# A change to a kernel

A Trainium2 kernel in raw Bass. Each change is traced through the code before it is run; then its result is given, and at the end why.

## The inputs

From the reference program:

~~~python
D_MODEL = 1024
BATCH = 1
SEQ = 512
DEPTH = 1
GRID_W = 64
CTX_LEN = 256
GLA_HEADS = 4
GLA_DK = 64
GLA_DV = 128
GLA_KEY = GLA_HEADS * GLA_DK
GLA_VAL = GLA_HEADS * GLA_DV
GLA_RANK = 16
GLA_CHUNK = 64
GATE_NORMALIZER = 16.0
POOL_WINDOWS = (2, 4, 8, 16)
POOL_GROUPS = 4
POOL_CH = 128
POOL_WIDTH = POOL_GROUPS * POOL_CH
N_BRANCHES = 2
N_EXPERTS = 16
D_EXPERT = 1024
EC_CAPACITY = 2
EPS = 1e-6
CTX_COLS = (GLA_KEY, GLA_VAL, GLA_RANK, GLA_RANK)
N_CTX_COLS = GLA_KEY + GLA_VAL + 2 * GLA_RANK
ALL_COLS = (N_CTX_COLS, GLA_KEY, GLA_VAL, POOL_WIDTH, N_BRANCHES * D_MODEL)
D_IN = N_CTX_COLS + GLA_KEY + GLA_VAL + POOL_WIDTH + N_BRANCHES * D_MODEL
DEPTH_2 = 2
HEAD_DIM = 64
ROPE_THETA = 10000.0
NORM_EPS = 1e-6
QUERY_BLOCK = 128
N_MEM = 256
SWA_HEADS = 8
SWA_KV_HEADS = 2
SWA_WINDOW = 128
NSA_HEADS = 8
NSA_KV_GROUPS = 2
NSA_CMP_BLOCK = 32
NSA_CMP_STRIDE = 16
NSA_SEL_BLOCK = 64
NSA_N_SEL = 16
NSA_WINDOW = 512
NSA_FORCE_BONUS = 1e4
MLA_HEADS = 8
N_BRANCH = 3
def setup_inputs(seed=0):
    out = dict(first_inputs(seed))
    for name, value in second_inputs(seed + 1).items():
        if name != "x":
            out[name + "_2"] = value
    return out
def setup_inputs(seed=0):
    import zlib
    import numpy as np
    out = dict(_drawn_inputs(seed))
    spreads = {}
    factors = {'ctx': 2.72,
     'c_ctx': 3.761,
     'norm1_g': 6.382,
     'norm2_g': 7.023,
     'b_decay': 6.935,
     'gla_norm_g': 8.0,
     'swa_sinks_2': 5.187,
     'nsa_pe_k_2': 8.0,
     'nsa_pe_v_2': 2.712,
     'mla_q_norm_2': 4.65,
     'mla_kv_norm_2': 2.802,
     'norm_xattn_2': 3.425}
    for name, (base, spread) in spreads.items():
        noise = np.random.default_rng([zlib.crc32(name.encode()), seed]).standard_normal(out[name].shape)
        drawn = base * np.exp(spread * noise) if base else spread * noise
        out[name] = jnp.asarray(drawn.astype(out[name].dtype))
    for name, factor in factors.items():
        out[name] = (out[name] * factor).astype(out[name].dtype)
    return out
~~~

## The kernel

This version passes the check below. Parts that the changes do not touch are left out, as marked.

~~~python
from contextlib import ExitStack
import concourse.bass as bass
from concourse import mybir
import numpy as np
F32 = mybir.dt.float32
I32 = mybir.dt.int32
U32 = mybir.dt.uint32
ALU = mybir.AluOpType
ACT = mybir.ActivationFunctionType
AX = mybir.AxisListType
P = 128
T, D, CTX, MEM = 512, 1024, 256, 256
KD, TT = D // P, T // P
# ... lines 14 to 18 left out
HEADS, HD = 8, 64
# ... lines 20 to 35 left out
def numbered(stages):
    first, n = {}, 0
    for name, count in stages:
        first[name] = n
# ... lines 40 to 47 stand in the diff
    ("rms_mix", 1), ("a_fm", 10), ("v", 4), ("ot0", 4), ("merge0", 16),
    ("kcvc", 2), ("b_fm", 12), ("cmp", 4), ("ot1", 4), ("merge1", 16),
    ("kr", 2), ("lat", 5), ("rms_q", 1), ("rms_kv", 1), ("q_fm", 16), ("k_fm", 8), ("v_mla", 4),
    ("ot2", 4), ("merge2", 16), ("out", 8),
    ("rms_x", 1), ("rms_m", 1), ("xq", 4), ("xk", 4), ("xv", 2), ("ot3", 4), ("xo", 8),
# ... lines 53 to 63 left out
    at, n = {}, 0
    for name, width in parts:
        at[name] = (n, width)
# ... lines 67 to 107 left out
    same = (r[:, None] // CHUNK) == (r[None, :] // CHUNK)
# ... lines 109 to 124 left out
def two_blocks(nc, stream, xT_d, ctxT_d, memT_d, pos_d, cst_d, cs1_d, cse_d, inv_d, pr1_d, pr2_d, out_d):
    ctx = ExitStack()
    with ctx:
        def sb(name, shape, dt=F32):
            return ctx.enter_context(nc.sbuf_tensor(name, shape, dt))
        def sem(name):
            return ctx.enter_context(nc.semaphore(name))
# ... lines 132 to 141 left out
        bank = ctx.enter_context(nc.psum_tensor("bank", [P, 8, 512], F32))
# ... lines 143 to 156 left out
        hc = carve(2048, "p (k t) -> p k t", k=KD)
# ... lines 158 to 162 left out
        vall = carve(3072, "p (m t) -> p m t", m=6)
# ... lines 164 to 170 left out
        decay = carve(48, "p (d c) -> p d c", d=4)
        gT = carve(2048, "p (m t) -> p m t", m=4)
# ... lines 173 to 175 left out
        SS = poolreg.rearrange("p (d c e) -> p d c e", d=4, c=12)
# ... lines 177 to 182 left out
        kdT = yflat[:, 0:3072].rearrange("p (m d c) -> p m d c", m=6, d=4)
# ... lines 184 to 201 left out
        cosT, sinT, cosM, sinM = [carve(T) for _ in range(4)]
        pr2 = carve(N_PR2)
        Q = carve(4096, "p (m t) -> p m t", m=8)
        K = carve(4096, "p (m t) -> p m t", m=8)
# ... lines 206 to 211 left out
        probs = carve(3 * T, "p (b n) -> p b n", b=3)
        probsT = carve(2 * T, "p (b n) -> p b n", b=2)
# ... lines 214 to 220 left out
        nmax, nbias, den, esink, rden, coef = [small[:, i, :] for i in range(6)]
        nsink = carve(8)
# ... lines 223 to 245 left out
        made1, taken1 = sem("made1"), sem("taken1")
        made2, taken2 = sem("made2"), sem("taken2")
# ... lines 248 to 261 left out
        masked = sem("masked")
        intra_done = sem("intra_done")
# ... lines 264 to 269 stand in the diff
        sel_ready, xs_taken = sem("sel_ready"), sem("xs_taken")
        gate_made, up_made, silu_made = sem("gate_made"), sem("up_made"), sem("silu_made")
# ... lines 272 to 276 left out
        scored, biased, exped, cmp_masked = sem("scored"), sem("biased"), sem("exped"), sem("cmp_masked")
# ... lines 278 to 290 left out
            def bank(self, n):
                return bank[:, BANK0 + n % BANKS, :]
            def wait_made(self, eng, n):
                eng.wait_ge(self.made_sem, self.base + n + 1)
            def wait_taken(self, eng, n):
                eng.wait_ge(self.taken_sem, self.base + n + 1)
        def units():
            out = []
            for qt in range(TT):
                for hh in range(HEADS):
                    g, t = hh // 4, hh % 4
# ... lines 302 to 308 stand in the diff
                for branch in range(3):
# ... lines 310 to 316 stand in the diff
                                     v=[vcmp[0:NCMP, :]], vc=64 * g)
                        else:
                            u.update(q=Q[r, 4 + t, P * qt:P * qt + P], k=K[r, branch - 1, 0:P * (qt + 1)],
                                     nk=P * (qt + 1), kind="causal", vc=64 * g,
                                     v=[vtok[:, j, P * branch:P * branch + P] for j in range(qt + 1)])
                        out.append(u)
            for qt in range(TT):
                for hh in range(HEADS):
                    out.append(dict(sec=2, qt=qt, h=hh, q=Q[0:MLA_D, hh, P * qt:P * qt + P],
                                    k=K[0:MLA_D, hh, 0:P * (qt + 1)], nk=P * (qt + 1), scale=MLA_D ** -0.5,
                                    kind="causal", v=[vmla[:, j, P * (hh // 2):P * (hh // 2) + P] for j in range(qt + 1)],
                                    vc=64 * (hh % 2),
                                    sink=None, gate=None, first=True, col=64 * hh, last=hh == HEADS - 1))
            for qt in range(TT):
                for hh in range(4):
                    out.append(dict(sec=3, qt=qt, h=hh, q=Q[:, hh, P * qt:P * qt + P], k=K[:, hh, 0:MEM], nk=MEM,
                                    scale=P ** -0.5, kind="full",
                                    v=[vmla[:, j, P * hh:P * hh + P] for j in range(2)], vc=0,
                                    sink=None, gate=None, first=True, col=P * hh, last=hh == 3))
# ... lines 336 to 341 left out
        N_UNITS = len(UNITS)
# ... lines 343 to 347 left out
        def _(sp):
# ... lines 349 to 357 left out
        @block.tensor
        def _(pe):
# ... lines 360 to 365 stand in the diff
                    if s == self.seen:
                        pe.wait_ge(landed[s % RING], self.rot0 * 16 + 16 * (s // RING + 1))
                        self.seen += 1
                    a = ring[:, s % RING, (self.pos % SLOT) * P:(self.pos % SLOT + n) * P]
# ... lines 370 to 375 stand in the diff
                def finish(self, tiles, slots):
# ... lines 377 to 385 left out
            W = [None]
            N = [None]
            def mm(out, lhsT, rhs, start, stop, loose=False, hold=False):
                ins = pe.matmul(out, lhsT, rhs, start=start, stop=stop, skip_group_check=loose)
                return ins
            def release():
                n = W[0].pending()
                if n:
                    pe.drain().then_inc(slot_read, n)
            def begin(n):
                if n >= BANKS:
                    N[0].wait_taken(pe, n - BANKS)
                return N[0].bank(n)
            def gemm(n, rhs, nk, width=T, m=P):
                b = begin(n)
                for k in range(nk):
                    ins = mm(b[0:m, 0:width], W[0].tile(), rhs(k), k == 0, k == nk - 1)
                ins.then_inc(N[0].made_sem, 1)
                release()
            def gemm_tok(n0, lhs, count, nk, width):
                quads = [W[0].tile(4) for _ in range(nk)]
                for m in range(count):
                    b = begin(n0 + m)
                    for k in range(nk):
                        ins = mm(b[:, 0:width], lhs(k, m), quads[k][:, 0:width], k == 0, k == nk - 1)
                    ins.then_inc(N[0].made_sem, 1)
                release()
# ... lines 413 to 423 left out
            for i in range(3):
# ... lines 425 to 430 left out
                ins.then_inc(made1, 1)
                release()
            for i in range(3):
                N[0].wait_taken(pe, n1("ada", i))
# ... lines 435 to 437 left out
                ins.then_inc(made1, 1)
            rms_sum(n1("rms_x"), 0, KD)
            rms_sum(n1("rms_c"), KD, KD, CTX)
            xh = lambda k: h[:, k, :]
# ... lines 442 to 445 left out
            def gemm2(n):
                ws = [W[0].tile() for _ in range(KD)]
                for i, (src, w) in enumerate(((xh, T), (ch, CTX))):
                    b = begin(n + i)
                    for k in range(KD):
                        ins = mm(b[:, 0:w], ws[k], src(k), k == 0, k == KD - 1)
                    ins.then_inc(made1, 1)
                release()
            gemm2(n1("k", 0))
            gemm2(n1("k", 2))
# ... lines 456 to 465 stand in the diff
                pe.wait_ge(pooled, g + 1)
                mm(b, pr1[:, pwo + P * g:pwo + P * (g + 1)], pT[:, g, :], True, True).then_inc(made1, 1)
            wuo = PR1["wup"][0]
# ... lines 469 to 493 stand in the diff
                hh, m = u // 4, u % 4
                pe.wait_ge(masked, u + 1)
                for dr in range(2):
                    ins = mm(bank[:, hh, P * m:P * (m + 1)], vall[:, 2 + m, P * hh:P * (hh + 1)], pmask[:, u % 2, dr, :],
                             m == 0 and dr == 0, False, loose=True)
# ... lines 499 to 508 left out
            for u in range(17):
                if u < 16:
# ... lines 511 to 513 left out
                    for dr in range(2):
                        d = 2 * dr + hh // 2
                        ins = mm(b[:, P * dr:P * (dr + 1)], km[r, d, P * m:P * (m + 1)], qm[r, d, P * m:P * (m + 1)],
                                 True, True, loose=True)
                    ins.then_inc(made1, 1)
                if u >= 1:
                    intra(u - 1)
            for hh in range(4):
                b = begin(n1("rms_o", hh))
                pe.wait_ge(o_squared, hh + 1)
                mm(b, c_("ones"), osq[:, hh, :], True, True).then_inc(made1, 1)
            pe.wait_ge(o_made, 4)
            def merge(name, b_no, branches, rhs, first):
# ... lines 527 to 533 left out
            N[0].wait_taken(pe, n1("merge", 31))
# ... lines 535 to 539 left out
            for m in range(TT):
                for half in range(2):
# ... lines 542 to 544 left out
                    ins.then_inc(made1, 1)
# ... lines 546 to 602 left out
            for p in range(8):
                for i, src in enumerate((slot, affT)):
                    b = begin(n1("selw", 2 * p + i))
                    mm(b, cse[0:E, so + P * p:so + P * p + P], src, True, True).then_inc(made1, 1)
            N[0].wait_taken(pe, n1("selw", 15))
            for t in range(8):
# ... lines 609 to 611 left out
                ins.then_inc(made1, 1)
            rms_sum(n1("rms_f"), 3 * KD, KD)
            with pe.Fori(0, LAYERS) as l:
# ... lines 615 to 617 left out
                ub = l * N_UNITS
                sq0 = l * SQ_LAYER + SQ_ONE
                def rope(name, n_tiles, rhs, nk, perm, raw, m=P):
                    for i, (what, j) in enumerate(rope_order(n_tiles)):
                        if what == "raw":
                            gemm(no(name, i), rhs, nk)
                        else:
                            b = begin(no(name, i))
                            N[0].wait_taken(pe, no(name, rope_order(n_tiles).index(("raw", j))))
                            mm(b[0:m, :], c_(perm)[0:m, 0:m], raw(j)[0:m], True, True).then_inc(made2, 1)
# ... lines 628 to 670 stand in the diff
                            ins.then_inc(made2, 1)
                    N[0].wait_taken(pe, no(f"ot{sec}", 3))
                def merge(b_no):
# ... lines 674 to 695 left out
                mm(b[:, 0:NCMP], p2("w2k"), cmp1[:, 0, 0:NCMP], True, True).then_inc(made2, 1)
                b = begin(no("cmp", 3))
                mm(b[0:NCMP, 0:P], cmp1[:, 1, 0:NCMP], p2("w2v"), True, True).then_inc(made2, 1)
# ... lines 699 to 704 left out
                mm(b, c_("permM"), lat[:, 5, :], True, True).then_inc(made2, 1)
# ... lines 706 to 744 left out
            for k in range(KD):
                pe.wait_ge(squared, SQ_ONE + LAYERS * SQ_LAYER + k + 1)
                mm(b, c_("ones"), sq[:, k % 2, :], k == 0, k == KD - 1).then_inc(summed, 1)
            pe.drain().then_inc(made1, 1)
        @block.scalar
        def _(act):
# ... lines 751 to 753 left out
            act.dma_start(hc, ctxT_d).then_inc(loaded, 16)
# ... lines 755 to 766 left out
            def inv_root(N, n, slot_, features, width=T):
                N.wait_made(act, n)
                act.activation(rstd[:, slot_, 0:width], N.bank(n)[:, 0:width], ACT.Ln, bias=c_("eps"),
                               scale=1.0 / features).then_inc(N.taken_sem, 1)
# ... lines 771 to 776 left out
            act.activation(c2[:, :, 0:2], p1("c2").rearrange("p (k c) -> p k c", c=2), ACT.Silu).then_inc(c2_ready, 1)
            squares(lambda k: x[:, k, :], KD, 0)
            squares(lambda k: hc[:, k, :], KD, KD, CTX)
# ... lines 780 to 789 stand in the diff
                act.drain()
                act.activation(las[:, 1, :], las[:, 1, :], ACT.Exp, scale=-1.0)
# ... lines 792 to 795 left out
                act.activation(decay[:, d, :], las[:, 0, :].rearrange("p (c t) -> p c t", c=12)[:, :, 63 if d < 2 else 0],
                               ACT.Exp, scale=s)
                act.activation(qe[:, d, :], las[:, 0, CTX:], ACT.Exp, scale=s)
# ... lines 799 to 806 stand in the diff
            N.wait_taken(act, n1("s", 15))
            for hh in range(4):
                n = n1("rms_o", hh)
# ... lines 810 to 812 left out
                act.activation(rstd[:, hh % 2, :], N.bank(n), ACT.Ln, bias=c_("eps"), scale=1.0 / DV
                               ).then_inc(taken1, 1)
                act.drain()
                act.activation(rstd[:, hh % 2, :], rstd[:, hh % 2, :], ACT.Exp, scale=-0.5).then_inc(rstd_o, 1)
# ... lines 817 to 823 left out
            N.wait_taken(act, n1("merge", 31))
# ... lines 825 to 830 left out
            act.activation(aff[:, 1, :, :], aff[:, 0, :, :], ACT.Exp).then_inc(affe, 1)
            with act.Fori(0, E // 2) as pair:
                for half in range(2):
                    act.wait_ge(gate_made, pair * 2 + (half + 1))
                    act.activation(sg[:, half, :], bank[:, half, :], ACT.Silu).then_inc(silu_made, 1)
                for half in range(2):
                    act.wait_ge(a_turned, pair * 2 + (half + 1))
                    act.activation(aT[:, 4 * half:4 * half + 4, :].rearrange("p k c -> p (k c)"),
                                   bank[:, 4 + half, :], ACT.Copy).then_inc(aT_ready, 1)
# ... lines 840 to 845 left out
            with act.Fori(0, LAYERS) as l:
                N = Numbers(LAY, made2, taken2, l * N_LAY)
                no = N.no
                ub = l * N_UNITS
# ... lines 850 to 856 stand in the diff
                            act.wait_ge(biased, ub + n + 1)
                            if s >= 3:
                                act.wait_ge(turned, ub + n - 2)
# ... lines 860 to 883 stand in the diff
                squares(lambda k: x[:, k, :], KD, sq0)
# ... lines 885 to 890 left out
                for i in range(2):
                    N.wait_made(act, no("cmp", i))
                    act.activation(cmp1[:, i, 0:NCMP], N.bank(no("cmp", i))[:, 0:NCMP], ACT.Silu
                                   ).then_inc(taken2, 1)
# ... lines 895 to 921 left out
            act.wait_ge(made1, N_ONE + 1)
            act.activation(rstd[:, 0, :], bank[:, BANK0, :], ACT.Ln, bias=c_("eps"), scale=1.0 / D)
            act.drain()
            act.activation(rstd[:, 0, :], rstd[:, 0, :], ACT.Exp, scale=-0.5).then_inc(rstd_made, 1)
# ... lines 926 to 930 left out
        def _(pool):
# ... lines 932 to 971 left out
        def _(dve):
# ... lines 973 to 975 left out
            def take(N, n, out, src=None, m=P, width=512):
                N.wait_made(dve, n)
                dve.tensor_copy(out, N.bank(n)[0:m, 0:width] if src is None else src).then_inc(N.taken_sem, 1)
# ... lines 979 to 994 left out
            for i in range(3):
                n = n1("adaT", i)
                N.wait_made(dve, n)
                dve.tensor_tensor(mods[:, 16 * i:16 * i + 16, :].rearrange("p (j q) c -> p j q c", j=4),
                                  N.bank(n).rearrange("p (q j r) -> p j q r", q=4, j=4)[:, :, :, 0:2],
                                  p1("ada_b")[:, 16 * i:16 * i + 16].rearrange("p (j q c) -> p j q c", j=4, c=1)
                                  .to_broadcast([P, 4, 4, 2]), ALU.add).then_inc(taken1, 1)
# ... lines 1002 to 1013 left out
            for g in range(4):
# ... lines 1015 to 1017 left out
                dve.tensor_copy(pu[g].rearrange("p (r c) -> p r c", r=ROWS)[:, :, 8:72],
                                N.bank(n1("pool", g)).rearrange("p (r c) -> p r c", r=ROWS)).then_inc(taken1, 1)
                dr().then_inc(pool_in, 1)
            for j in range(2):
                take(N, n1("k", 2 * j), kall[:, j, CTX:])
                take(N, n1("k", 2 * j + 1), kall[:, j, 0:CTX], width=CTX)
            take(N, n1("r"), rbuf[:, CTX:])
            take(N, n1("r", 1), rbuf[:, 0:CTX], width=CTX)
# ... lines 1026 to 1034 stand in the diff
                                  ).then_inc(taken1, 1)
            for d in range(4):
# ... lines 1037 to 1043 stand in the diff
                dr().then_inc(la_in, 1)
                dve.wait_ge(la_log, d + 1)
# ... lines 1046 to 1060 left out
                mid, last = (31, 63) if d < 2 else (32, 0)
# ... lines 1062 to 1066 left out
                pr = d % 2
                dve.tensor_tensor(kd, kd, kall[:, pr, :], ALU.mult).then_inc(kd_made, 1)
# ... lines 1069 to 1076 stand in the diff
                                    ).then_inc(taken1, 1)
            dve.memset(SS[:, :, 0, :], 0.0)
# ... lines 1079 to 1097 stand in the diff
                N.wait_made(dve, n)
                if u >= 2:
                    dve.wait_ge(intra_done, u - 1)
                for d_ in range(2):
# ... lines 1102 to 1105 left out
                dr().then_inc(taken1, 1)
            for hh in range(4):
                dve.wait_ge(rstd_o, hh + 1)
# ... lines 1109 to 1114 stand in the diff
                if not first:
                    dr()
# ... lines 1117 to 1121 left out
                else:
                    dve.tensor_tensor(tmp[:, :], half, N.bank(n), ALU.mult)
                    dr()
                    dve.tensor_tensor(y[:, t, :], y[:, t, :], tmp[:, :], ALU.add).then_inc(N.taken_sem, 2)
# ... lines 1126 to 1128 left out
            for t in range(8):
                n = n1("out", t)
                N.wait_made(dve, n)
                dve.scalar_tensor_tensor(out=x[:, t, :], in0=N.bank(n), scalar=mods[:, 16 + t, 0:1], in1=x[:, t, :],
                                         op0=ALU.mult, op1=ALU.add).then_inc(taken1, 1)
# ... lines 1134 to 1144 left out
            dve.tensor_tensor(aff[:, 0, :, :], lg, stat[:, 0, :].rearrange("p (m o) -> p m o", o=1)
                              .to_broadcast([P, TT, E]), ALU.subtract).then_inc(taken1, 1)
# ... lines 1147 to 1202 left out
            for p in range(8):
# ... lines 1204 to 1206 left out
                dve.tensor_scalar(tmp[:, :], N.bank(a), ce_("cidx"), None, ALU.is_equal).then_inc(taken1, 1)
                dr()
                dve.tensor_tensor(selw[:, p, :], tmp[:, :], N.bank(b), ALU.mult).then_inc(taken1, 1)
            for t in range(8):
                n = n1("scatter", t)
                N.wait_made(dve, n)
                dve.scalar_tensor_tensor(out=x[:, t, :], in0=N.bank(n), scalar=mods[:, 40 + t, 0:1], in1=x[:, t, :],
                                         op0=ALU.mult, op1=ALU.add).then_inc(taken1, 1)
# ... lines 1215 to 1226 left out
            for i, (s_, c_t, f, sg_) in enumerate(((sinT, cosT, "freq", "sign"), (sinM, cosM, "freqM", "signM"))):
# ... lines 1228 to 1241 left out
                dve.tensor_scalar(c_t, c_t, -2.0, 1.0, ALU.mult, ALU.add)
                dr()
            with dve.Fori(0, LAYERS) as l:
                N = Numbers(LAY, made2, taken2, l * N_LAY)
# ... lines 1246 to 1259 stand in the diff
                            dve.tensor_tensor(rope2, N.bank(n), sin_, ALU.mult)
                            dr()
# ... lines 1262 to 1272 stand in the diff
                                if u["kind"] == "window" and nk > P:
                                    dve.tensor_tensor(S[:, 0:P], S[:, 0:P], c_("recent"), ALU.add)
                                dr()
                            if u["kind"] == "cmp":
# ... lines 1277 to 1289 stand in the diff
                                dve.wait_ge(exped, ub + n + 1)
                                dve.scalar_tensor_tensor(out=probs[:, n % 3, 0:nk], in0=probs[:, n % 3, 0:nk], scalar=1.0,
# ... lines 1292 to 1301 stand in the diff
                                dve.tensor_tensor(den[:, c8], den[:, c8], esink[:, c8], ALU.add)
                                dr()
                            if u["kind"] == "cmp":
                                dve.tensor_scalar(den[:, c8], den[:, c8], 1e-30, None, ALU.max)
# ... lines 1306 to 1308 left out
                            if u["first"] and u["h"] == 0 and u["qt"] >= 2:
                                N.wait_made(dve, no(f"ot{sec}", u["qt"] - 2))
                            if u["gate"] is None:
                                ins = dve.tensor_scalar(dst, O, rden[:, c8], None, ALU.mult)
                            else:
                                qt_, gc = u["gate"]
                                gate = sgate[:, qt_, gc:gc + 1]
# ... lines 1316 to 1323 left out
                            if u["last"]:
                                dr().then_inc(tok_done, 1)
                dve.wait_ge(loaded_pr2, l * 16 + 16)
                dve.tensor_scalar(nsink, p2("sinks"), -1.0, None, ALU.mult)
# ... lines 1328 to 1334 stand in the diff
                dve.wait_ge(sgate_made, l + 1)
# ... lines 1336 to 1342 left out
                def blocks(i, name):
                    src = K[:, 2 + i, :]
                    win = bass.AP(tensor=src.tensor, offset=src.offset, ap=[list(src.ap[0]), [1, 32], [16, NCMP]])
                    dve.tensor_tensor(cmpb, win, p2(name).rearrange("p (j o) -> p j o", o=1)
# ... lines 1347 to 1353 stand in the diff
                take(N, no("cmp", 3), vcmp[0:NCMP, :], m=NCMP, width=P)
                attend(1)
                for t in range(8):
                    merge(N, "merge1", t, 2 * t, False, g0 + 8 + t + 1)
# ... lines 1358 to 1364 left out
                dve.tensor_tensor(lat[:, 5, :], rope1[:, 0, :], rope2, ALU.add).then_inc(taken2, 1)
# ... lines 1366 to 1381 left out
                def residual(name):
                    for t in range(8):
                        n = no(name, t)
                        N.wait_made(dve, n)
                        dve.tensor_tensor(x[:, t, :], N.bank(n), x[:, t, :], ALU.add).then_inc(taken2, 1)
# ... lines 1387 to 1413 left out
def weight_stream(w):
    stream = np.zeros((SLOTS, P, SLOT * P), np.float32)
    at = [0]
    def put(block, tiles=1):
# ... lines 1418 to 1425 left out
    def quads(m, k):
# ... lines 1427 to 1429 left out
        at[0] = slots * SLOT
    ada, win = w["ada_w"][0], w["w_in"][0]
# ... lines 1432 to 1457 left out
        for half, name in ((0, "w_gate_e"), (0, "w_up_e"), (1, "w_gate_e"), (1, "w_up_e"),
                           (0, "w_down_e"), (1, "w_down_e")):
# ... lines 1460 to 1462 left out
    for l in range(LAYERS):
# ... lines 1464 to 1469 left out
        def merge(b, name):
# ... lines 1471 to 1493 left out
        for hh in range(HEADS):
            fm(w["mla_w_q_b_2"][l], MLA_D * hh, 3, MLA_D)
        for hh in range(HEADS):
# ... lines 1497 to 1567 left out
~~~

## The check

Each version is built for the chip and then run in the instruction-level simulator with its race detector on. The run must end, and the outputs must be finite and agree with the reference within bounds. A version can fail by a data race, a semaphore race, a deadlock, NaN or inf, wrong values, a read of memory that it has not written, or a refusal by the build. The simulator fills memory that was never written with NaN and refuses most reads of bytes that still belong to an earlier tile.

## Change 1, to the kernel above

~~~diff
--- before.py
+++ after.py
@@ -40,8 +40,8 @@
         n += count
     return first, n
 ONE, N_ONE = numbered([
-    ("ada", 3), ("adaT", 3), ("rms_x", 1), ("rms_c", 1), ("pool", 4), ("k", 4), ("r", 2), ("q", 2), ("v", 6), ("g", 4),
-    ("poolw", 4), ("zk", 16), ("kv", 22), ("s", 16), ("rms_o", 4), ("merge", 32), ("out", 8),
+    ("ada", 3), ("adaT", 3), ("rms_x", 1), ("rms_c", 1), ("pool", 4), ("k", 4), ("r", 2), ("q", 2), ("v", 2),
+    ("poolw", 4), ("zk", 24), ("kv", 11), ("s", 16), ("rms_o", 4), ("merge", 32), ("out", 8),
     ("rms_2", 1), ("h2k", 8), ("logits", 1), ("affT", 1), ("slotT", 1), ("gather", 16), ("selw", 16), ("scatter", 8),
     ("rms_f", 1)])
 LAY, N_LAY = numbered([
@@ -264,6 +264,7 @@
         heads_done = sem("heads_done")
         o_squared = sem("o_squared")
         rstd_o = sem("rstd_o")
+        g_silu = sem("g_silu")
         o_made = sem("o_made")
         affx, affe = sem("affx"), sem("affe")
         aff_made, slot_made = sem("aff_made"), sem("slot_made")
@@ -302,7 +303,7 @@
                     r = slice(64 * g, 64 * g + 64)
                     k0 = max(0, qt - 1)
                     out.append(dict(sec=0, qt=qt, h=hh, q=Q[r, t, P * qt:P * qt + P], k=K[r, 0, P * k0:P * (qt + 1)],
-                                    nk=P * (qt + 1 - k0), scale=HD ** -0.5, kind="window",
+                                    nk=P * (qt + 1 - k0), scale=1.0, kind="window",
                                     v=[vtok[:, j, 0:P] for j in range(k0, qt + 1)], vc=64 * g, sink=hh,
                                     gate=None, first=True, col=64 * hh, last=hh == HEADS - 1))
             for qt in range(TT):
@@ -310,7 +311,7 @@
                     for hh in range(HEADS):
                         g, t = hh // 4, hh % 4
                         r = slice(64 * g, 64 * g + 64)
-                        u = dict(sec=1, qt=qt, h=hh, scale=HD ** -0.5, sink=None, gate=(qt, 3 * hh + branch),
+                        u = dict(sec=1, qt=qt, h=hh, scale=1.0, sink=None, gate=(qt, 3 * hh + branch),
                                  first=branch == 0, col=64 * hh, last=branch == 2 and hh == HEADS - 1)
                         if branch == 0:
                             u.update(q=Q[r, t, P * qt:P * qt + P], k=cmp1[r, 2, 0:NCMP], nk=NCMP, kind="cmp",
@@ -360,6 +361,7 @@
             class Weights:
                 def __init__(self, slots_before):
                     self.rot0, self.pos, self.seen, self.back = slots_before, 0, 0, 0
+                    self.held = False
                 def tile(self, n=1):
                     s = self.pos // SLOT
                     assert (self.pos + n - 1) // SLOT == s
@@ -370,6 +372,8 @@
                     self.pos += n
                     return a
                 def pending(self):
+                    if self.held:
+                        return 0
                     done = self.pos // SLOT - self.back
                     self.back += done
                     return done
@@ -456,10 +460,16 @@
             gemm2(n1("r"))
             gemm(n1("q", 0), xh, KD)
             gemm(n1("q", 1), xh, KD)
-            gemm_tok(n1("v"), lambda k, m: (hc[:, k, P * m:P * m + P] if m < 2 else h[:, k, P * (m - 2):P * (m - 1)]),
-                     6, KD, 512)
-            for g in range(4):
-                gemm(n1("g", g), xh, KD)
+            quads = [W[0].tile(4) for _ in range(KD)]
+            W[0].held = True
+            def values(n, m):
+                b = begin(n)
+                for k in range(KD):
+                    lhs = hc[:, k, P * m:P * m + P] if m < 2 else h[:, k, P * (m - 2):P * (m - 1)]
+                    ins = mm(b, lhs, quads[k], k == 0, k == KD - 1)
+                ins.then_inc(made1, 1)
+            values(n1("v", 0), 0)
+            values(n1("v", 1), 1)
             pwo = PR1["poolw"][0]
             for g in range(4):
                 b = begin(n1("poolw", g))
@@ -469,25 +479,32 @@
             N[0].wait_taken(pe, n1("r", 1))
             for d in range(4):
                 for i, (o, w) in enumerate(((CTX, T), (0, CTX))):
-                    b = begin(n1("zk", 4 * d + i))
+                    b = begin(n1("zk", 6 * d + i))
                     mm(b[:, 0:w], pr1[:, wuo + P * d:wuo + P * (d + 1)], rbuf[:, o:o + w], True, True
                        ).then_inc(made1, 1)
+                values(n1("zk", 6 * d + 2), 2 + d)
+                if d == 3:
+                    W[0].held = False
+                    release()
+                gemm(n1("zk", 6 * d + 3), xh, KD)
                 pe.wait_ge(kd_made, d + 1)
                 for i, (a, b_) in enumerate(((0, 4), (4, 6))):
-                    b = begin(n1("zk", 4 * d + 2 + i))
+                    b = begin(n1("zk", 6 * d + 4 + i))
                     for m in range(a, b_):
                         ins = pe.transpose(b[:, P * (m - a):P * (m - a + 1)], kd[:, P * m:P * (m + 1)], c_("ident"))
                     ins.then_inc(made1, 1)
-            N[0].wait_taken(pe, n1("zk", 15))
+            N[0].wait_taken(pe, n1("zk", 23))
             for i in range(11):
-                for dr in range(2):
-                    b = begin(n1("kv", 2 * i + dr))
-                    c = i if dr == 0 else (3 - i if i < 4 else 15 - i)
+                b = begin(n1("kv", i))
+                for d in range(4):
+                    c = i if d < 2 else (3 - i if i < 4 else 15 - i)
                     r = slice(64 * (c % 2), 64 * (c % 2) + 64)
-                    for pr in range(2):
-                        ins = mm(b[:, 256 * pr:256 * pr + 256], kdT[r, c // 2, 2 * dr + pr, :],
-                                 vall[r, c // 2, 256 * pr:256 * pr + 256], True, True, loose=True)
-                    ins.then_inc(made1, 1)
+                    for half in range(2):
+                        hh = 2 * (d % 2) + half
+                        ins = mm(b[64 * half:64 * half + 64, P * d:P * d + P],
+                                 kdT[r, c // 2, d, 64 * half:64 * half + 64],
+                                 vall[r, c // 2, P * hh:P * hh + P], True, True, loose=True)
+                ins.then_inc(made1, 1)
             pe.wait_ge(gla_ops, 4)
             pe.wait_ge(state_made, 11)
             def intra(u):
@@ -628,43 +645,43 @@
                 def attend(sec):
                     us = SECTION[sec]
                     first = us[0]["n"]
-                    for s in range(len(us) + 3):
+                    for s in range(len(us) + 4):
                         if s < len(us):
                             u = us[s]
                             n = u["n"]
-                            if s >= 2:
-                                pe.wait_ge(exped, ub + n - 1)
-                            mm(bank[:, n % 2, 0:u["nk"]], u["q"], u["k"], True, True).then_inc(scored, 1)
-                        if 1 <= s <= len(us):
-                            u = us[s - 1]
+                            if s >= 3:
+                                pe.wait_ge(exped, ub + n - 2)
+                            mm(bank[:, n % 3, 0:u["nk"]], u["q"], u["k"], True, True).then_inc(scored, 1)
+                        if 2 <= s <= len(us) + 1:
+                            u = us[s - 2]
                             n = u["n"]
                             pe.wait_ge(exped, ub + n + 1)
                             if u["kind"] == "cmp":
                                 pe.wait_ge(cmp_masked, l * N_CMPU + cmp_no[n] + 1)
-                            if s - 1 >= 2:
+                            if s - 2 >= 2:
                                 pe.wait_ge(turned_out, ub + n - 1)
                             for b in range(u["nb"]):
                                 w = min(P, u["nk"] - P * b)
-                                ins = pe.transpose(bank[0:w, 2 + n % 2, P * b:P * b + P],
+                                ins = pe.transpose(bank[0:w, 3 + n % 2, P * b:P * b + P],
                                                    probs[:, n % 3, P * b:P * b + w], c_("ident"))
                             ins.then_inc(turned, 1)
-                        if 2 <= s <= len(us) + 1:
-                            u = us[s - 2]
+                        if 3 <= s <= len(us) + 2:
+                            u = us[s - 3]
                             n = u["n"]
                             pe.wait_ge(turned_out, ub + n + 1)
-                            if s - 2 >= 2:
+                            if s - 3 >= 2:
                                 pe.wait_ge(o_taken, ub + n - 1)
                             for b in range(u["nb"]):
                                 w = min(P, u["nk"] - P * b)
-                                ins = mm(bank[:, 4 + n % 2, 0:P],
+                                ins = mm(bank[:, 5 + n % 2, 0:P],
                                          probsT[0:w, n % 2, P * b:P * b + P], u["v"][b], b == 0, b == u["nb"] - 1)
                             ins.then_inc(pv_made, 1)
-                        if s >= 3 and us[s - 3]["last"]:
-                            qt = us[s - 3]["qt"]
+                        if s >= 4 and us[s - 4]["last"]:
+                            qt = us[s - 4]["qt"]
                             n = no(f"ot{sec}", qt)
-                            if qt >= 2:
-                                N[0].wait_taken(pe, n - 2)
-                            b = bank[:, 6 + qt % 2, :]
+                            if qt >= 1:
+                                N[0].wait_taken(pe, n - 1)
+                            b = bank[:, 7, :]
                             pe.wait_ge(tok_done, l * 16 + 4 * sec + qt + 1)
                             for k in range(4):
                                 ins = pe.transpose(b[:, P * k:P * k + P], otok[:, qt % 2, P * k:P * k + P], c_("ident"))
@@ -780,10 +797,6 @@
             N.wait_taken(act, n1("adaT", 2))
             inv_root(N, n1("rms_x"), 0, D)
             inv_root(N, n1("rms_c"), 1, D, CTX)
-            N.wait_taken(act, n1("v", 5))
-            for g in range(4):
-                N.wait_made(act, n1("g", g))
-                act.activation(gT[:, g, :], N.bank(n1("g", g)), ACT.Silu).then_inc(taken1, 1)
             for d in range(4):
                 act.wait_ge(la_in, d + 1)
                 act.activation(las[:, 1, :], las[:, 0, :], ACT.Abs)
@@ -799,8 +812,11 @@
                 act.activation(qm[:, d, :], las[:, 1, CTX:], ACT.Exp, scale=s)
                 act.activation(km[:, d, :], las[:, 1, CTX:], ACT.Exp, scale=-s)
                 if d >= 1:
-                    N.wait_made(act, n1("zk", 4 * d - 1))
+                    N.wait_made(act, n1("zk", 6 * d - 1))
                 act.activation(kd, las[:, 2, :], ACT.Exp, scale=-s).then_inc(expo_out, 1)
+            for hh in range(4):
+                N.wait_taken(act, n1("zk", 6 * hh + 3))
+                act.activation(gT[:, hh, :], gT[:, hh, :], ACT.Silu).then_inc(g_silu, 1)
             for hh in range(4):
                 act.wait_ge(heads_done, hh + 1)
                 act.activation(osq[:, hh, :], bank[:, hh, :], ACT.Square).then_inc(o_squared, 1)
@@ -850,7 +866,7 @@
                 sq0 = l * SQ_LAYER + SQ_ONE
                 def attend(sec):
                     us = SECTION[sec]
-                    for s in range(len(us) + 3):
+                    for s in range(len(us) + 4):
                         if s < len(us):
                             u = us[s]
                             n = u["n"]
@@ -860,24 +876,24 @@
                             if u["sink"] is not None:
                                 act.activation(esink[:, n % 8:n % 8 + 1], p2("sinks", u["sink"]), ACT.Exp,
                                                bias=nbias[:, n % 8:n % 8 + 1])
-                            act.activation(probs[:, n % 3, 0:u["nk"]], bank[:, n % 2, 0:u["nk"]], ACT.Exp,
+                            act.activation(probs[:, n % 3, 0:u["nk"]], bank[:, n % 3, 0:u["nk"]], ACT.Exp,
                                            bias=nbias[:, n % 8:n % 8 + 1], scale=u["scale"],
                                            accum_out=den[:, n % 8:n % 8 + 1]).then_inc(exped, 1)
-                        if 1 <= s <= len(us):
-                            u = us[s - 1]
+                        if 2 <= s <= len(us) + 1:
+                            u = us[s - 2]
                             n = u["n"]
                             act.wait_ge(turned, ub + n + 1)
-                            if s - 1 >= 2:
+                            if s - 2 >= 2:
                                 act.wait_ge(pv_made, ub + n - 1)
                             w = min(P, u["nk"])
-                            act.activation(probsT[0:w, n % 2, 0:P * u["nb"]], bank[0:w, 2 + n % 2, 0:P * u["nb"]],
+                            act.activation(probsT[0:w, n % 2, 0:P * u["nb"]], bank[0:w, 3 + n % 2, 0:P * u["nb"]],
                                            ACT.Copy).then_inc(turned_out, 1)
-                        if s >= 3 and us[s - 3]["last"]:
-                            qt = us[s - 3]["qt"]
+                        if s >= 4 and us[s - 4]["last"]:
+                            qt = us[s - 4]["qt"]
                             n = no(f"ot{sec}", qt)
                             N.wait_made(act, n)
                             act.activation(OT[:, :, P * qt:P * qt + P],
-                                           bank[:, 6 + qt % 2, :].rearrange("p (k t) -> p k t", k=4), ACT.Copy
+                                           bank[:, 7, :].rearrange("p (k t) -> p k t", k=4), ACT.Copy
                                            ).then_inc(taken2, 1)
                 act.wait_ge(x_made, l * KD + KD)
                 act.dma_start(pr2, pr2_d[bass.ds(l, 1)].rearrange("a p n -> p (a n)")).then_inc(loaded_pr2, 16)
@@ -1026,9 +1042,8 @@
             for j in range(2):
                 N.wait_made(dve, n1("q", j))
                 dve.tensor_scalar(qx[:, j, :], N.bank(n1("q", j)), DKH ** -0.5, None, ALU.mult).then_inc(taken1, 1)
-            for m in range(6):
+            for m in range(2):
                 take(N, n1("v", m), vall[:, m, :])
-            N.wait_taken(dve, n1("g", 3))
             for g in range(4):
                 N.wait_made(dve, n1("poolw", g))
                 dve.tensor_scalar(mixT[:, g, :], N.bank(n1("poolw", g)), p1("pool_scale", g), None, ALU.mult
@@ -1037,7 +1052,7 @@
                 if d >= 1:
                     dve.wait_ge(expo_out, d)
                 for i, (o, w) in enumerate(((CTX, T), (0, CTX))):
-                    n = n1("zk", 4 * d + i)
+                    n = n1("zk", 6 * d + i)
                     N.wait_made(dve, n)
                     dve.tensor_scalar(las[:, 0, o:o + w], N.bank(n)[:, 0:w], p1("b_decay", d), None, ALU.add
                                       ).then_inc(taken1, 1)
@@ -1069,8 +1084,10 @@
                 dve.tensor_tensor(qe[:, d, :], qe[:, d, :], qx[:, pr, :], ALU.mult)
                 dve.tensor_tensor(qm[:, d, :], qm[:, d, :], qx[:, pr, :], ALU.mult)
                 dve.tensor_tensor(km[:, d, :], km[:, d, :], kall[:, pr, CTX:], ALU.mult).then_inc(gla_ops, 1)
+                take(N, n1("zk", 6 * d + 2), vall[:, 2 + d, :])
+                take(N, n1("zk", 6 * d + 3), gT[:, d, :])
                 for i, (a, b_) in enumerate(((0, 4), (4, 6))):
-                    n = n1("zk", 4 * d + 2 + i)
+                    n = n1("zk", 6 * d + 4 + i)
                     N.wait_made(dve, n)
                     dve.tensor_copy(kdT[:, a:b_, d, :],
                                     N.bank(n)[:, 0:P * (b_ - a)].rearrange("p (m c) -> p m c", c=P)
@@ -1079,19 +1096,13 @@
             dve.memset(rbuf, 0.0)
             dr()
             for i in range(11):
-                for d_ in range(2):
-                    n = n1("kv", 2 * i + d_)
-                    N.wait_made(dve, n)
-                    c = i if d_ == 0 else (3 - i if i < 4 else 15 - i)
-                    for pr in range(2):
-                        for half in range(2):
-                            r = slice(64 * half, 64 * half + 64)
-                            d = 2 * d_ + pr
-                            dve.scalar_tensor_tensor(
-                                out=SS[r, d, i + 1, :], in0=SS[r, d, i, :], scalar=decay[r, d, c:c + 1],
-                                in1=N.bank(n)[r, 256 * pr + P * half:256 * pr + P * half + P],
-                                op0=ALU.mult, op1=ALU.add)
-                    dr().then_inc(taken1, 1)
+                n = n1("kv", i)
+                N.wait_made(dve, n)
+                for d in range(4):
+                    c = i if d < 2 else (3 - i if i < 4 else 15 - i)
+                    dve.scalar_tensor_tensor(out=SS[:, d, i + 1, :], in0=SS[:, d, i, :], scalar=decay[:, d, c:c + 1],
+                                             in1=N.bank(n)[:, P * d:P * d + P], op0=ALU.mult, op1=ALU.add)
+                dr().then_inc(taken1, 1)
                 dr().then_inc(state_made, 1)
             for u in range(16):
                 n = n1("s", u)
@@ -1109,6 +1120,7 @@
                 dve.scalar_tensor_tensor(out=oT[:, hh, :], in0=bank[:, hh, :], scalar=p1("gn"), in1=rstd[:, hh % 2, :],
                                          op0=ALU.mult, op1=ALU.mult)
                 dr()
+                dve.wait_ge(g_silu, hh + 1)
                 dve.tensor_tensor(oT[:, hh, :], oT[:, hh, :], gT[:, hh, :], ALU.mult).then_inc(o_made, 1)
             def merge(N, name, t, i, first, gate_no):
                 n = N.no(name, i + 1)
@@ -1246,14 +1258,15 @@
                 no = N.no
                 ub = l * N_UNITS
                 rs = l * R_LAYER + R_ONE
-                def rope(name, n_tiles, raw, out, cos_, sin_):
+                def rope(name, n_tiles, raw, out, cos_, sin_, scaled=0):
                     order = rope_order(n_tiles)
                     for i, (what, j) in enumerate(order):
                         n = no(name, i)
                         dr()
                         N.wait_made(dve, n)
                         if what == "raw":
-                            dve.tensor_copy(raw(j), N.bank(n)).then_inc(taken2, 1)
+                            dve.tensor_scalar(raw(j), N.bank(n), HD ** -0.5 if j < scaled else 1.0, None, ALU.mult
+                                              ).then_inc(taken2, 1)
                             dr()
                             dve.tensor_tensor(rope1[:, j % 2, :], raw(j), cos_, ALU.mult)
                         else:
@@ -1262,11 +1275,11 @@
                             dve.tensor_tensor(out(j), rope1[:, j % 2, :], rope2, ALU.add).then_inc(taken2, 1)
                 def attend(sec):
                     us = SECTION[sec]
-                    for s in range(len(us) + 2):
+                    for s in range(len(us) + 3):
                         if s < len(us):
                             u = us[s]
                             n, nk, c8 = u["n"], u["nk"], slice(u["n"] % 8, u["n"] % 8 + 1)
-                            S = bank[:, n % 2, :]
+                            S = bank[:, n % 3, :]
                             dve.wait_ge(scored, ub + n + 1)
                             if u["kind"] in ("causal", "window"):
                                 dve.tensor_tensor(S[:, nk - P:nk], S[:, nk - P:nk], c_("causal"), ALU.add)
@@ -1277,13 +1290,16 @@
                                 o = NCMP * u["qt"]
                                 dve.tensor_tensor(S[:, 0:nk], S[:, 0:nk], c_("cmp_add")[:, o:o + NCMP], ALU.add)
                                 dr()
-                            dve.tensor_reduce(nmax[:, c8], S[:, 0:nk], AX.X, ALU.max, negate=True)
-                            dr()
-                            if u["sink"] is not None:
-                                dve.tensor_scalar(nbias[:, c8], nmax[:, c8], u["scale"],
-                                                  nsink[:, u["sink"]:u["sink"] + 1], ALU.mult, ALU.min
+                            if u["scale"] == 1.0 and u["sink"] is None:
+                                dve.tensor_reduce(nbias[:, c8], S[:, 0:nk], AX.X, ALU.max, negate=True
                                                   ).then_inc(biased, 1)
                             else:
+                                dve.tensor_reduce(nmax[:, c8], S[:, 0:nk], AX.X, ALU.max, negate=True)
+                                dr()
+                            if u["sink"] is not None:
+                                dve.tensor_tensor(nbias[:, c8], nmax[:, c8], nsink[:, u["sink"]:u["sink"] + 1],
+                                                  ALU.min).then_inc(biased, 1)
+                            elif u["scale"] != 1.0:
                                 dve.tensor_scalar(nbias[:, c8], nmax[:, c8], u["scale"], None, ALU.mult
                                                   ).then_inc(biased, 1)
                             if u["kind"] == "cmp":
@@ -1292,10 +1308,10 @@
                                                          in1=c_("cmp_mul")[:, o:o + NCMP], op0=ALU.mult, op1=ALU.mult)
                                 dr().then_inc(cmp_masked, 1)
                                 dve.tensor_reduce(den[:, c8], probs[:, n % 3, 0:nk], AX.X, ALU.add)
-                        if s >= 2:
-                            u = us[s - 2]
+                        if s >= 3:
+                            u = us[s - 3]
                             n, c8 = u["n"], slice(u["n"] % 8, u["n"] % 8 + 1)
-                            O = bank[:, 4 + n % 2, u["vc"]:u["vc"] + u["w"]]
+                            O = bank[:, 5 + n % 2, u["vc"]:u["vc"] + u["w"]]
                             dst = otok[:, u["qt"] % 2, u["col"]:u["col"] + u["w"]]
                             dve.wait_ge(pv_made, ub + n + 1)
                             if u["sink"] is not None:
@@ -1328,7 +1344,7 @@
                 dve.wait_ge(rstd_made, rs + 1)
                 norm(lambda k: x[:, k, :], lambda k: h[:, k, :], lambda k: p2("norm_mix", k), 0, KD, inc=h_made)
                 rope("a_fm", 5, lambda j: (Q[:, j, :] if j < 4 else K[:, 0, :]),
-                     lambda j: (Q[:, j, :] if j < 4 else K[:, 0, :]), cosT, sinT)
+                     lambda j: (Q[:, j, :] if j < 4 else K[:, 0, :]), cosT, sinT, scaled=4)
                 for m in range(TT):
                     take(N, no("v", m), vtok[:, m, :], width=408)
                 dr()
@@ -1347,7 +1363,7 @@
                                       .to_broadcast([P, 32, NCMP]), ALU.add).then_inc(blocks_made, 1)
                 blocks(0, "pek")
                 rope("b_fm", 6, lambda j: (Q[:, j, :] if j < 4 else K[:, j - 4, :]),
-                     lambda j: (Q[:, 4 + j, :] if j < 4 else K[:, j - 4, :]), cosT, sinT)
+                     lambda j: (Q[:, 4 + j, :] if j < 4 else K[:, j - 4, :]), cosT, sinT, scaled=4)
                 N.wait_made(dve, no("cmp", 0))
                 blocks(1, "pev")
                 take(N, no("cmp", 2), cmp1[:, 2, 0:NCMP], width=NCMP)
~~~

### Trace

1. Hunks in order.
- `ONE`: "v" 6→2, "g" removed, "zk" 16→24, "kv" 22→11.
- New semaphore `g_silu`.
- Section 0 and 1 units get `scale=1.0`.
- `Weights.held` makes `pending()` return 0.
- PE value tiles: two run before `poolw`; four move into the zk loop with one g gemm each. The kv phase uses one bank per step.
- PE `attend`: scores in banks 0-2, transposes 3-4, PV 5-6, `ot` 7, with one more stage.
- ACT: g silu now runs in place on `gT`; `attend` is re-staged.
- DVE: takes, kv recurrence, `g_silu` wait, `rope` scaling, bias computation and `attend` re-staged.

2. Numbering. PE makes v0, v1, poolw 0-3, then for each d zk 6d, 6d+1, 6d+2 (values), 6d+3 (g), 6d+4, 6d+5. DVE takes 6d and 6d+1, later `take(N, n1("zk", 6 * d + 2), ...)`, 6d+3, then 6d+4 and 6d+5. Both sides run in number order. Every `taken1` increment from v0 through s15 now comes from DVE, so the removed `N.wait_taken(dve, n1("g", 3))` and the ACT wait on v5 guarded a change of engine that no longer exists. ACT resumes at rms_o after `N.wait_taken(act, n1("s", 15))`. No wait can be met by the wrong increment.

3. Can the zk loop lock? Fixed banks 0-3 hold the GLA outputs, which suggests a numbered ring of four, though the constant is left out. At d=0, value tile 2 needs taken n-4, a poolw tile, and DVE gives that first. Transpose tile 4 needs zk0 taken, and DVE takes it at the loop top. PE waits `kd_made` = 1, which DVE increments before taking tile 2. At d=3 the tiles are 18 to 23 with the same relations. With a ring of two, tile 4 would need tile 2, which DVE takes after `kd_made` without needing tile 4. No cycle.

4. Is `kd` overwritten before its transpose? ACT waits made on `6 * d - 1`: 5, 11, 17, the second transpose of d-1. That closes it.

5. Weights. `quads` takes 32 tiles. `held` keeps their slots through g0, g1 and g2, which is 24 more tiles. At d=3 `held = False; release()` follows the last values call, and its `pe.drain().then_inc(slot_read, n)` covers all value matmuls. Stream order is still v, then g. Does the ring hold 56 tiles (plus any shared slot)? If not, g2's slot never lands and PE hangs. `RING` and `SLOT` are in left-out lines, so this stays open.

6. Data of the late tiles. Value m reads `h[:, k, P * (m - 2):...]` for m=2..5, matching `vall[:, 2 + d]`. `N.wait_taken(pe, n1("zk", 23))` orders all `vall` and `kdT` writes before kv. Whether anything in the loop overwrites `h` lies in left-out carving; no printed write does.

7. `gT`. DVE writes raw g, then ACT waits `n1("zk", 6 * hh + 3)` = 3, 9, 15, 21 and applies Silu in place with `g_silu`. DVE waits `g_silu` hh+1 before multiplying. ACT issues all four before its `heads_done` waits, so no cycle arises.

8. kv. For i=0: d=0,1 use c=0, d=2,3 use c=3. Each matmul has K=64, M=64, N=128, output `b[64*half:..., P*d:...]`; four column blocks fill exactly 512 fp32. Head 2*(d%2)+half matches the old `256 * pr + P * half`. Each `start=True` clears bits over bank × quadrants but not data, and nothing accumulates, so earlier columns survive. At i=10, c is 10 and 5. Values and shapes agree.

9. Does that bank suffer a collision? c=i and c=3-i or 15-i have opposite parity, so d<2 reads partitions from one 64-row half and d≥2 from the other: i=0 gives rows 0-63, then 64-127. Both write the same bank and quadrants. The Trainium skill's PSUM page says TensorE writes from different row tiles into one bank × quadrant can collide and that software must order them. The old code gave each direction its own bank. Here d=1 half 0 and d=2 half 0 are separated by one matmul and no wait. On silicon this is a real hazard. The skill also says matmuls start and complete in program order, and column blocks are disjoint, so an address-based detector would see nothing. Whether the simulator checks row tiles is not shown.

10. Recurrence. DVE writes `SS[:, d, i + 1, :]` from `SS[:, d, i, :]`; the drains after the d loop separate consecutive i. One PSUM input only. `state_made` ends at 11, as PE waits.

11. `attend` on PE. Score n writes bank n%3 and waits `exped` ub+n-2, meaning unit n-3 is exponentiated; DVE finished with that bank before `biased`. Transpose of n at s=n+2 waits `turned_out` for n-2, bank 3+n%2. PV at s=n+3 waits `o_taken` for n-2, bank 5+n%2. `ot` at s=n+4 uses bank 7 and waits the previous `ot` taken.

12. Buffers. `probs` n%3: ACT waits `turned` ub+n-2, so unit n-3 is transposed; PE did that at s=n-1. `probsT` n%2: ACT waits `pv_made` for n-2, issued at PE step n+1, while ACT copies at n+2. The eight-deep `den` and `nbias` exceed the three-step lag.

13. Deadlock at step s=10: PE score 10 needs exp 7; transpose 8 needs exp 8 and copy 6; PV 7 needs copy 7 (ACT step 9) and O 5 taken (DVE step 8). DVE step 10 needs score 10 and PV 7, both PE step 10. In section 3 with qt=2, the first O is unit 8 at DVE step 11 and waits `ot` 0, made at PE step 7. Last trip: DVE reaches s=len+2 for the last O; PE and ACT reach len+3 for `ot`. All complete.

14. Bank 4 formerly held PV and now holds odd transposes; numbered tiles may also sit there. The first transpose waits `exped`, which follows `biased`, and both DVE and ACT have made their earlier takes in queue order. After the section, `N[0].wait_taken(pe, no(f"ot{sec}", 3))` covers everything read.

15. Scaling. Raw Q tiles j<4 are scaled before rotation, and the permutation matmul reads the scaled raw, so both halves carry 1/8. Compressed attention uses unrotated `Q[r, t]`, also scaled. K is unscaled. Additive masks are no longer shrunk, which only strengthens them. Bias: section 0 gives min(-max, -sink); section 1 gives the negated max directly with `biased`; section 2 keeps the multiply after `dr()`. One branch fires per unit.

16. Final bank: ACT reads fixed `bank[:, BANK0, :]`. With four banks, the old N_ONE of 185 was not on phase 0 and passed, so the PE side does not depend on the numbering phase that shrank by 11.

17. Weighing. Counts, handshakes and arithmetic agree on the printed lines. The riskiest new access is the kv bank shared by two row halves, closed for an in-order view by matmuls completing in program order; next is slot capacity under `held`, which rests on unseen constants. The forecast is a pass, with B or D as the alternatives.

Verdict before the run: it passes the check (chance of passing: 75 in 100).

### Result

The version failed with a data race.

~~~text
PsumBankConflict: PSUM bank conflict (core 0): PE WRITE(bank) and the earlier PE WRITE(bank) both use PSUM bank 7, partitions 0-31, and nothing orders them: the earlier instruction is PE instruction #339 and engine PE is only synchronized with PE instructions through #336. PSUM collision: two Tensor Engine matmuls from different row tiles (stationary operands at SBUF partitions 0 and 64, tiling mode 64x64) write the same PSUM bank quadrant (partitions 0-63 and 0-63) without ordering. The PE array runs different row tiles of one tiling mode concurrently; on trn2 this is NRT error 1004 (PSUM_COLLISION) at 4 or more fp32 columns per matmul and silently wrong sums at 1-2 columns.
Prior Instruction I-584 :  PE Matmult out=[dt.float32@bank_set+3712:[[4096, 64], [1, 128]]] in=[dt.float32@arena_set+7521:[[28096, 64], [1, 128]], dt.float32@y_set+128:[[4096, 64], [1, 64]]] start_tensor_calc=True stop_tensor_calc=True tile_size=(64, 64) tile_position=(0, 0) 
Current Instruction I-586 :  PE Matmult out=[dt.float32@bank_set+3840:[[4096, 64], [1, 128]]] in=[dt.float32@arena_set+1805921:[[28096, 64], [1, 128]], dt.float32@y_set+262912:[[4096, 64], [1, 64]]] start_tensor_calc=True stop_tensor_calc=True tile_size=(64, 64) tile_position=(64, 0) 
~~~

## Trying a fix

Step 9 found this. I-584 is the `kv` matmul at d=1, half 0, from partition 0; I-586 is d=2, half 0, from partition 64. Both write bank 7 unordered. Each direction needs its own bank; a wait inside one bank would stall PE.

~~~diff
--- before.py
+++ after.py
@@ -42,5 +42,5 @@
 ONE, N_ONE = numbered([
     ("ada", 3), ("adaT", 3), ("rms_x", 1), ("rms_c", 1), ("pool", 4), ("k", 4), ("r", 2), ("q", 2), ("v", 2),
-    ("poolw", 4), ("zk", 24), ("kv", 11), ("s", 16), ("rms_o", 4), ("merge", 32), ("out", 8),
+    ("poolw", 4), ("zk", 24), ("kv", 22), ("s", 16), ("rms_o", 4), ("merge", 32), ("out", 8),
     ("rms_2", 1), ("h2k", 8), ("logits", 1), ("affT", 1), ("slotT", 1), ("gather", 16), ("selw", 16), ("scatter", 8),
     ("rms_f", 1)])
@@ -496,6 +496,7 @@
             N[0].wait_taken(pe, n1("zk", 23))
             for i in range(11):
-                b = begin(n1("kv", i))
                 for d in range(4):
+                    if d % 2 == 0:
+                        b = begin(n1("kv", 2 * i + d // 2))
                     c = i if d < 2 else (3 - i if i < 4 else 15 - i)
                     r = slice(64 * (c % 2), 64 * (c % 2) + 64)
@@ -505,5 +506,6 @@
                                  kdT[r, c // 2, d, 64 * half:64 * half + 64],
                                  vall[r, c // 2, P * hh:P * hh + P], True, True, loose=True)
-                ins.then_inc(made1, 1)
+                    if d % 2 == 1:
+                        ins.then_inc(made1, 1)
             pe.wait_ge(gla_ops, 4)
             pe.wait_ge(state_made, 11)
@@ -1097,11 +1099,13 @@
             dr()
             for i in range(11):
-                n = n1("kv", i)
-                N.wait_made(dve, n)
                 for d in range(4):
+                    n = n1("kv", 2 * i + d // 2)
+                    if d % 2 == 0:
+                        N.wait_made(dve, n)
                     c = i if d < 2 else (3 - i if i < 4 else 15 - i)
                     dve.scalar_tensor_tensor(out=SS[:, d, i + 1, :], in0=SS[:, d, i, :], scalar=decay[:, d, c:c + 1],
                                              in1=N.bank(n)[:, P * d:P * d + P], op0=ALU.mult, op1=ALU.add)
-                dr().then_inc(taken1, 1)
+                    if d % 2 == 1:
+                        dr().then_inc(taken1, 1)
                 dr().then_inc(state_made, 1)
             for u in range(16):
~~~

Each bank now receives matmuls from one 64-row half, and its reuse waits for DVE's take, so row tiles no longer meet there. The 22 numbers get 22 increments on each side, and every later number returns to its value in the passing kernel. The full-width recurrence stays. The remaining risk is a second fault that this one hid, in slot capacity under `held` or in the restaged `attend`; a pass is likelier. Chance of passing: 80 in 100.

The patched version passed the check.

The run confirms that giving each direction its own numbered tile closes the conflict; the patched version was not run on a chip. It cures the fault and takes back one part of the change: each `kv` step uses two numbered tiles again. "Each direction needs its own bank" is too strong: a PE wait on the completion of the `d=1` matmuls before `d=2` would also order them. "Each bank now receives matmuls from one 64-row half" holds per numbered tile; a reused bank can take either half.

## Why change 1 failed

The rule is in the message and in the Trainium skill's PSUM page: different row tiles of one tiling mode may not write one bank × quadrant at the same time, disjoint columns included. Each matmul here writes 128 columns, and the page measured error 1004 from 4 upward, so the hazard is real on the chip. Before the change, one bank per `dr` protected these lines, with bank reuse passing through `wait_taken`.

The trace in hindsight. Step 9 found the exact pair, cited the rule, and then set it aside: "an address-based detector would see nothing". It did not reconcile that rule with program order, and step 17 then "closed" the bank with program order. The Trainium skill's TensorE page shows matmuls of different row groups overlapping, with starts about 4 ns apart: they start and complete in order and still run at the same time. The check runs a race detector, and the page that step 9 cited leaves the ordering to software, so the lack of any wait between `d=1` and `d=2` should have decided it.

Step 3's ring of four does not fit the message: in the failing version "kv" starts at number 50, and `BANK0 + n % BANKS` equal to 7 within eight banks fits three banks from 5. The no-cycle finding stands, since tile 4 then waits for tile 1, which DVE takes at the loop top. Step 16 repeats the four banks, but its old `N_ONE` of 185 is right, and the failing version's sum is 174. Its remark that the old count was off phase 0 survives with three banks, since 185 leaves a remainder of 2; the patched version is back at 185. Step 5's open slot question is settled for the simulator by the patched version, which keeps `held`.

To carry over. When a change merges matmuls into one PSUM bank, list each one's stationary start partition and output quadrants; if different row tiles of one tiling mode meet in one bank quadrant with neither a wait on the earlier one's completion nor an explicit drain between them, count it as a race, since disjoint columns and program order do not help.
